# A change to a kernel

A Trainium2 kernel in raw Bass. Each change is traced through the code before it is run; then its result is given, and at the end why.

## The inputs

From the reference program:

~~~python
D_MODEL = 2048
BATCH = 1
SEQ = 512
DEPTH = 1
DEC_BATCH = 8
DEC_SEQ = 4
PAST_LEN = 2048
PAGE_SIZE = 128
N_HEADS = 8
HEAD_DIM = 128
ATTN_WIDTH = N_HEADS * HEAD_DIM
N_KV_HEADS = 2
GROUP = N_HEADS // N_KV_HEADS
KV_WIDTH = N_KV_HEADS * HEAD_DIM
IDX_HEADS = 16
IDX_DIM = 64
TOPK_MAX = 256
QBLOCK = 128
ROPE_THETA = 10000.0
CONV_WIDTH = D_MODEL - ATTN_WIDTH
CONV_KERNEL = 31
D_FF = -(-8 * D_MODEL // (3 * 256)) * 256
EPS = 1e-6
SPLIT_SIZES = (ATTN_WIDTH, KV_WIDTH, KV_WIDTH, IDX_HEADS * IDX_DIM, IDX_DIM, IDX_HEADS, 2 * CONV_WIDTH)
IN_WIDTH = sum(SPLIT_SIZES)
kernel_name = 'dsa_conformer_hybrid_step'
_gather_rows = jax.vmap(lambda rows, idx: rows[idx])
_drawn_inputs = setup_inputs
def setup_inputs(seed: int = 0) -> dict:
    key = jax.random.key(seed)
    ks = jax.random.split(key, 20)
    f32 = jnp.float32
    n_pages = PAST_LEN // PAGE_SIZE
    n_pool = (DEC_BATCH * n_pages * 5) // 4
    def nrm(k, shape, s):
        return jax.random.normal(k, shape, f32) * s
    page_table = jax.random.permutation(ks[6], n_pool)[:DEC_BATCH * n_pages].reshape(DEC_BATCH, n_pages).astype(jnp.int32)
    return {
        'x_prompt': nrm(ks[0], (BATCH, SEQ, D_MODEL), 1.0),
        'x_sample': nrm(ks[1], (DEC_BATCH, DEC_SEQ, D_MODEL), 1.0),
        'cache_k': nrm(ks[2], (DEPTH, n_pool, PAGE_SIZE, N_KV_HEADS, HEAD_DIM), 1.0),
        'cache_v': nrm(ks[3], (DEPTH, n_pool, PAGE_SIZE, N_KV_HEADS, HEAD_DIM), 1.0),
        'cache_idx_k': nrm(ks[4], (DEPTH, n_pool, PAGE_SIZE, IDX_DIM), 1.0),
        'state_conv': nrm(ks[5], (DEPTH, DEC_BATCH, CONV_KERNEL - 1, CONV_WIDTH), 0.5),
        'page_table': page_table,
        'norm_attn': 1.0 + nrm(ks[7], (DEPTH, D_MODEL), 0.05),
        'w_in': nrm(ks[8], (DEPTH, D_MODEL, IN_WIDTH), D_MODEL ** -0.5),
        'conv_dw': nrm(ks[9], (DEPTH, CONV_KERNEL, CONV_WIDTH), CONV_KERNEL ** -0.5),
        'conv_dw_bias': nrm(ks[10], (DEPTH, CONV_WIDTH), 0.02),
        'conv_ln_g': 1.0 + nrm(ks[11], (DEPTH, CONV_WIDTH), 0.05),
        'conv_ln_b': nrm(ks[12], (DEPTH, CONV_WIDTH), 0.02),
        'w_out': nrm(ks[13], (DEPTH, D_MODEL, D_MODEL), D_MODEL ** -0.5),
        'norm_ffn': 1.0 + nrm(ks[14], (DEPTH, D_MODEL), 0.05),
        'w_gate': nrm(ks[15], (DEPTH, D_MODEL, D_FF), D_MODEL ** -0.5),
        'w_up': nrm(ks[16], (DEPTH, D_MODEL, D_FF), D_MODEL ** -0.5),
        'w_down': nrm(ks[17], (DEPTH, D_FF, D_MODEL), D_FF ** -0.5),
        'norm_final': 1.0 + nrm(ks[18], (D_MODEL,), 0.05),
    }
def setup_inputs(seed=0):
    import zlib
    import numpy as np
    out = dict(_drawn_inputs(seed))
    spreads = {}
    factors = {'conv_dw_bias': 3.185, 'conv_ln_b': 6.484}
    for name, (base, spread) in spreads.items():
        noise = np.random.default_rng([zlib.crc32(name.encode()), seed]).standard_normal(out[name].shape)
        drawn = base * np.exp(spread * noise) if base else spread * noise
        out[name] = __import__('jax').numpy.asarray(drawn.astype(out[name].dtype))
    for name, factor in factors.items():
        out[name] = (out[name] * factor).astype(out[name].dtype)
    return out
~~~

## The kernel

This version passes the check below. Parts that the changes do not touch are left out, as marked.

~~~python
from contextlib import ExitStack, contextmanager
import numpy as np
import concourse.bass as bass
from concourse import mybir
F32 = mybir.dt.float32
F32R = mybir.dt.float32r
BF16 = mybir.dt.bfloat16
I32 = mybir.dt.int32
ALU = mybir.AluOpType
ACT = mybir.ActivationFunctionType
AX = mybir.AxisListType
P = 128
D = 2048
SEQ = 512
B, T = 8, 4
NS = B * T
NT = SEQ + NS
HALF = NT // 2
KT = D // P
NH, NKV, HD = 8, 2, 128
GRP = NH // NKV
IH, ID = 16, 64
PAST, PAGE = 2048, 128
NPG = PAST // PAGE
CW_, CK = 1024, 31
CT = CW_ // P
DFF = 5632
EPS = 1e-6
KP_, KS_ = min(256, SEQ // 4), min(256, (PAST + T) // 4)
INVALID, TAKEN, MASKED = -3.0e38, -3.3e38, -1.0e30
ISCALE = float(ID) ** -0.5 * float(IH) ** -0.5
ASCALE = float(HD) ** -0.5
# ... lines 33 to 39 stand in the diff
RING = 4
IB = 4
SLOTS, RSLOTS = 16, 12
SPP = 2
# ... lines 44 to 46 left out
P_QI = 0
P_U = P_QI + 4
P_Q = P_U + 8
P_K = P_Q + 4
P_V = P_K + 1
P_OUT = P_V + 1
P_FFN = P_OUT + KT // 2
P_CH = CJ + KT // 2
P_ALL = P_FFN + CH * P_CH
M_U, M_OUT, M_FFN, M_ALL = 2 * P_U + 1, 2 * P_OUT + 1, 2 * P_FFN + 1, 2 * P_ALL + 1
NCONST = 14
SEG = PAST // 4
SGW = SEG + NS
RB = 32
NB = SGW // RB
PAD = 16
NSK = PAST + NS
SW = [P * (i + 1) for i in range(4)]
SO = [0, 0, 256, 640]
BO = [0, 128, 384, 768]
# ... lines 67 to 70 left out
        self.fill = p + (2 + q) // RING + 1
        self.first = isinstance(p, int) and self.n < RING
class Chain:
    def __init__(self, eng, sem):
        self.eng, self.sem, self.n, self.reg = eng, sem, 0, 0
    def link(self, ins):
        ins.then_inc(self.sem, 1)
        self.n += 1
        self.eng.wait_ge(self.sem, self.n + self.reg)
# ... lines 80 to 87 left out
def build(nc, a, o):
    with ExitStack() as ctx:
        def sem(name):
            return ctx.enter_context(nc.semaphore(name))
        base = -(-nc.sbuf_base // 32) * 32
        ctx.enter_context(nc.sbuf_tensor("fence", [P, 53194], F32))
        def at(name, shape, dt, offset):
            return nc.alloc_sbuf_tensor_at(name, shape, dt, offset=base + offset)
# ... lines 96 to 101 left out
        ident = at("ident", [P, P], F32, C0)
# ... lines 103 to 107 left out
        S0 = C0 + 2816
# ... lines 109 to 112 left out
        biasP = at("biasP", [P, 1280], BF16, S0 + 31040)
# ... lines 114 to 118 left out
        kiT = at("kiT", [P, NT], F32, S0 + 47552)
        scP = at("scP", [P, 1152], F32, S0 + 49728)
        scS = at("scS", [P, SGW], F32, S0 + 54336)
# ... lines 122 to 129 left out
        R0 = S0 + 62656
# ... lines 131 to 135 left out
        rowselF = at("rowselF", [P, 2, P], F32, R0 + 24576)
        causF = at("causF", [P, P], F32, R0 + 25600)
# ... lines 138 to 140 left out
        vecA = at("vecA", [16, P], F32, S0 + 30208)
        cwN = at("cwN", [CK, CW_], F32, S0 + 26112)
        diag = at("diag", [P, 5, P], F32, S0 + 45376)
        idxN = at("idxN", [P, IB, NPG, ID], F32, R0)
# ... lines 145 to 150 stand in the diff
        hsel = at("hsel", [IH, P], F32, S0 + 30080)
        tsel = at("tsel", [P, NS], F32, S0 + 30592)
        tailm = at("tailm", [NS, NS], F32, S0 + 30720)
        rt = at("rt", [P, NT], F32, R0 + 23936)
        gbuf = at("gbuf", [P, SEQ + CK - 1 + B * (CK - 1 + T)], F32, R0)
        y = at("y", [P, CT, NT], F32, R0 + 3264)
        ga = at("ga", [P, NT], F32, R0 + 20672)
        sg = at("sg", [P, NT], F32, R0 + 22848)
        tg = at("tg", [P, P], F32, R0 + 26112)
        stN = at("stN", [120, 2, CW_], F32, S0)
        stT = at("stT", [P, CT, B * (CK - 1)], F32, S0 + 8192)
        cout = at("cout", [CK - 1 + NS, CW_], F32, S0 + 26880)
        tapS = at("tapS", [P, B, T, CK], F32, S0 + 17408)
        y2 = at("y2", [P, SEQ], F32, S0 + 21760)
        tap = at("tap", [P, 2, SEQ], F32, S0 + 49728)
        vT = at("vT", [P, NKV, NT], F32, S0 + 49728)
        kN = at("kN", [P, 5, 256], F32, S0 + 38848)
        mu = at("mu", [P, NT], F32, S0 + 21760)
        rl = at("rl", [P, NT], F32, S0 + 23936)
        sq = at("sq", [P, 2, NT], F32, S0 + 49728)
        pP = at("pP", [P, 3, SEQ], F32, S0 + 36672)
        pPT = at("pPT", [P, 2, 4, P], F32, S0 + 42816)
        ring_pages = at("ring_pages", [P, RSLOTS, 4, 256], F32, 0)
        own_pages = at("own_pages", [P, SLOTS - RSLOTS, 4, 256], F32, R0)
        late_pages = at("late_pages", [P, 4, 4, 256], F32, S0)
        kpT = [at("kpT0", [P, 2, NKV, 512], F32, R0 + 16384), at("kpT1", [P, 2, NKV, 512], F32, S0 + 54336)]
# ... lines 177 to 193 left out
        page = at("page", [P, B * NPG], I32, R0 + 27136)[64:65, :]
        m8 = at("m8", [P, 4, 8], F32, S0 + 36416)
        ps = ctx.enter_context(nc.psum_tensor("ps", [P, 8, 512], F32))
# ... lines 197 to 199 left out
        s_ev = sem("s_ev")
# ... lines 201 to 208 left out
        s_dve, s_pool = sem("s_dve"), sem("s_pool")
        s_wt, s_wtc = sem("s_wt"), sem("s_wtc")
        s_is, s_ir, s_ia = sem("s_is"), sem("s_ir"), sem("s_ia")
        s_caus = sem("s_caus")
        s_page = sem("s_page")
        s_ik = [sem(f"s_ik{i}") for i in range(IB)]
        s_iks = [sem(f"s_iks{i}") for i in range(IB)]
        s_it, s_ic = sem("s_it"), sem("s_ic")
        s_dt, s_dr, s_hs, s_xs = sem("s_dt"), sem("s_dr"), sem("s_hs"), sem("s_xs")
        s_st, s_stt, s_stc = sem("s_st"), sem("s_stt"), sem("s_stc")
        s_sg, s_conv, s_tg, s_tt, s_co = sem("s_sg"), sem("s_conv"), sem("s_tg"), sem("s_tt"), sem("s_co")
        s_tap, s_add = sem("s_tap"), sem("s_add")
        s_smul, s_ssum = sem("s_smul"), sem("s_ssum")
        s_topk = sem("s_topk")
        s_bias = sem("s_bias")
# ... lines 224 to 256 left out
        ic = a["cache_idx_k"][0]
        NPOOL = ic.shape[0]
        block = ctx.enter_context(nc.Block())
        def halves(ap):
            return ap.rearrange("p (h n) -> p h n", h=2)
# ... lines 262 to 270 left out
        def pv_bank(kv):
            rows = ps[:, (4, 7)[kv], 0:P].rearrange("p (b v g t) -> p b v g t", b=4, v=NKV, g=GRP)
            return rows[:, :, kv, :, :].rearrange("p b g t -> p g b t")
        def mixed(x, kv, g):
            c0 = SEQ + 4 * T * g
            return x[:, GRP * kv:GRP * kv + GRP, c0:c0 + 4 * T].rearrange("p g (b t) -> p g b t", b=4)
        def rows_out(eng, dst, src, last, width, sem_done):
            eng.copy(dst[:, 0:4, :], src.rearrange("p (i d) -> p i d", i=4))
            eng.copy(dst[0:NS, 4, :], last).then_inc(sem_done, 1)
# ... lines 280 to 292 stand in the diff
            s = n % SLOTS if n < 48 else n - 44
            return ring_pages[:, s, :, :] if s < RSLOTS else own_pages[:, s - RSLOTS, :, :]
        def turned_keys(q, kv):
# ... lines 296 to 298 left out
        def page_numbers(eng, g, k0, k1):
            at0 = [64 * g + NPG * (m % 4) + 4 * (m // 4) for m in range(16)]
            return [[eng.value_load(page[0:1, p + k:p + k + 1], min_val=0, max_val=NPOOL - 1) for k in range(k0, k1)]
                    for p in at0]
        def page_chunks(eng, k0, k1, landed, late):
            eng.wait_ge(s_page, 16)
            numbers = page_numbers(eng, 0, k0, k1)
            eng.wait_ge(s_mm, 2 * M_OUT)
            for n in list(range(48)) + list(range(60, 64)) + list(range(48, 60)):
                g, v = n // 32, n // 16 % 2
                if n == 32:
                    numbers = page_numbers(eng, 1, k0, k1)
                if n == RSLOTS:
                    eng.wait_ge(s_mix, CT)
                if SLOTS <= n < 48:
                    eng.wait_ge(s_chunk, 2 * (n - SLOTS + 1))
                elif 48 <= n < 60:
                    eng.wait_ge(s_chunk, 2 * (n - 12 + 1))
                for k in range(k0, k1):
                    eng.dma_start(page_slot(n)[:, k, :],
                                  (kc, vc)[v][bass.ds(numbers[n % 16][k - k0], 1), :, :].rearrange("a s d -> (a s) d")
                                  ).then_inc(landed[n % SLOTS] if n < 60 else late, 16)
        @block.sync
        def _(sp):
            def load(u, src, k=UK, cols=P):
                if not u.first:
                    sp.wait_ge(s_lo, u.n - RING + 1)
                sp.dma_start(raw[:, u.slot, 0:k, 0:cols], src).then_inc(s_raw[u.slot], 16)
            def col(w, c, hf):
                return w[:, UK * hf:UK * hf + UK, bass.ds(c, P)]
            sp.dma_start(ident[:, :], a["c_ident"]).then_inc(s_vec, 16)
            sp.dma_start(vecA[:, :], a["norm_attn"][0].rearrange("(k p) -> k p", p=P)).then_inc(s_vec, 16)
            for i in range(5):
                sp.dma_start(xN[i][0:tok[i], :], x_rows[i]).then_inc(s_xn[i], 16)
            sp.wait_ge(s_xn[3], 16)
# ... lines 334 to 338 left out
            with sp.Fori(1, 4) as i:
                for q in range(4):
                    load(Unit(P_QI + i, q), col(w_in, COL_QI + 256 * i + P * (q // 2), q % 2))
            def conv_input(i):
                for q in range(4):
# ... lines 344 to 351 stand in the diff
                for q in range(4):
                    load(Unit(P_Q + i, q), col(w_in, COL_Q + 256 * i + P * (q // 2), q % 2))
            for q in range(8):
                load(Unit(P_K, q), col(w_in, COL_K + P * (q // 2), q % 2))
            page_chunks(sp, 0, SPP, s_pg, s_late)
            def residual(i, s):
                sp.dma_start(xTr[:, s, :], xT_dram[:, bass.ds(2 * i + s, 1), :].rearrange("p a n -> p (a n)")
                             ).then_inc(s_xr[s], 16)
            sp.wait_ge(s_chunk, 2 * 36)
            for q in range(4):
                load(Unit(P_OUT, q), col(w_out, P * (q // 2), (1 - q, q % 2)[q // 2]))
            sp.wait_ge(s_sp[0], 32)
            sp.wait_ge(s_sp[1], 32)
            sp.wait_ge(s_gl, 4)
            for s in range(2):
                residual(0, s)
            with sp.Fori(1, 8) as i:
                for q in range(4):
                    load(Unit(P_OUT + i, q), col(w_out, 256 * i + P * (q // 2), q % 2))
                    if q % 2:
                        sp.wait_ge(s_ev, M_OUT + 2 * i + q // 2 - 1)
                        residual(i, q // 2)
            sp.dma_start(gfN[:, :], a["norm_final"].rearrange("(k p) -> k p", p=P)).then_inc(s_gf, 16)
# ... lines 375 to 385 left out
            for i in range(5):
                dst = o["y_prompt"][0][P * i:P * i + P, :] if i < 4 else o["y_sample"].rearrange("b t d -> (b t) d")
                for half, done, n in ((0, s_ya, 2 * i + 4), (1, s_yd, 2 * i + 2)):
                    sp.wait_ge(done, n)
                    sp.dma_start(dst[:, D // 2 * half:D // 2 * half + D // 2],
                                 yo[0:tok[i], i, D // 2 * half:D // 2 * half + D // 2]).then_inc(s_yo, 16)
            sp.wait_ge(s_yo, 160)
            sp.wait_ge(s_kio, 32)
            sp.wait_ge(s_cvo, 48)
            sp.wait_ge(s_ko, 32)
            sp.wait_ge(s_vo, 32)
        @block.gpsimd
        def _(pool):
# ... lines 399 to 403 left out
            pool.dma_start(page, a["page_table"].rearrange("(o b) n -> o (b n)", o=1)).then_inc(s_page, 16)
            nc.gpsimd.memset(ones[:, :], 1.0).then_inc(s_pool, 1)
            nc.gpsimd.memset(qpad[:, :, :, :], 0.0).then_inc(s_pool, 1)
            nc.gpsimd.memset(stat[:, :], EPS).then_inc(s_pool, 1)
# ... lines 408 to 413 left out
                pool.wait_ge(s_xe, 5 * (kb + 1))
                pool.dma_start(xT_dram[:, 4 * kb:4 * kb + 4, :], xT[:, kb % 2, :, :]).then_inc(s_sp[kb % 2], 16)
            pool.wait_ge(s_xl, 20)
# ... lines 417 to 433 stand in the diff
            pool.wait_ge(s_wtc, 2)
            pool.dma_start(stN[:, :, :], a["state_conv"][0].rearrange("(a b) s c -> (b s) a c", a=2)).then_inc(s_st, 16)
            pool.dma_start(o["conv_sample"][0][:, 0:CK - 1 - T, :], a["state_conv"][0][:, T:CK - 1, :]
# ... lines 437 to 441 left out
            def tap_sums(c, a0, a1):
                for k in range(max(a0, 1), a1):
                    n = (NA - 1) * c + k
                    pool.wait_ge(s_tap, NA * c + k + 1)
                    if k >= 2:
                        pool.wait_ge(s_add, n - 1)
                    nc.gpsimd.tensor_tensor(y2[:, :], y2[:, :], tap[:, (k - 1) % 2, :], ALU.add).then_inc(s_add, 1)
            def sampled_products(c):
                pool.wait_ge(s_tg, c + 1)
                if not (isinstance(c, int) and c == 0):
                    pool.wait_ge(s_ssum, 2 * c)
                for t in range(T):
                    nc.gpsimd.tensor_tensor(tapS[:, :, t, :], gs[:, :, t:t + CK], cw[:, bass.ds(c, 1), :].to_broadcast(
                        [P, B, CK]), ALU.mult).then_inc(s_smul, 1)
            pool.wait_ge(s_lo, 4 * P_U + 6)
            for q in range(4):
                low(Unit(P_U, 4 + q))
# ... lines 459 to 467 left out
            pool.wait_ge(s_co, CT)
# ... lines 469 to 471 left out
            def lows(p):
# ... lines 473 to 480 left out
            for c in range(CT):
                nc.gpsimd.tensor_tensor(y[:, c, :], y[:, c, :], rl[:, :], ALU.mult).then_inc(s_yn, 1)
# ... lines 483 to 492 left out
        def _(act):
# ... lines 494 to 504 left out
            act.wait_ge(s_pool, 3)
            act.wait_ge(s_ct, 1)
            nc.scalar.copy(vec[:, 0:16], ps[:, 0, 0:16]).then_inc(s_cc, 1)
# ... lines 508 to 534 left out
            nc.scalar.copy(vec[:, 16:56], ps[:, 4, 0:40]).then_inc(s_cc, 1)
            nc.scalar.copy(cw[:, :, :], ps[:, 5, 0:CT * CK].rearrange("p (c k) -> p c k", c=CT)).then_inc(s_cc, 1)
            for q in range(4, 6):
                hi(Unit(-1, 2 + q))
            def hi4(p):
                for q in range(4):
# ... lines 541 to 546 stand in the diff
                    act.wait_ge(s_is, n + 1)
                    if n >= 2:
                        act.wait_ge(s_ia, n - 1)
                    nc.scalar.activation(rel[:, n % 2, 0:SW[i]], ps[:, 4 + n % 4, 0:SW[i]], ACT.Relu).then_inc(s_ir, 1)
                    n += 1
            act.wait_ge(s_nt, 1)
            act.wait_ge(s_xl, 20)
# ... lines 554 to 576 stand in the diff
            def state_rows(c):
                act.wait_ge(s_tt, c + 1)
                nc.scalar.copy(cout[:, bass.ds(c * P, P)], ps[0:CK - 1 + NS, 6, 0:P]).then_inc(s_co, 1)
            def tap_products(c, a0, a1):
                for k in range(a0, a1):
                    if k >= 3:
                        act.wait_ge(s_add, (NA - 1) * c + k - 2)
                    if k == 0:
                        dst = y2[:, :]
                    else:
                        dst = tap[:, (k - 1) % 2, :]
                    nc.scalar.activation(dst, gbuf[:, ND + k:ND + k + SEQ], ACT.Copy,
                                         scale=cw[:, bass.ds(c, 1), ND + k]).then_inc(s_tap, 1)
            def conv_highs(i):
                act.wait_ge(s_tg, i)
                if not (isinstance(i, int) and i == 1):
                    act.wait_ge(s_conv, CN * (i - 1))
                for q in range(4):
                    tap_products(i - 1, NA * q // 4, NA * (q + 1) // 4)
                    hi(Unit(P_U + i, 4 + q))
            def conv_step(i):
                conv_highs(i)
                sigmoid_gate(M_U + 2 * i + 1)
# ... lines 600 to 625 left out
            act.wait_ge(s_ysl, CT)
            act.wait_ge(s_mm, 2 * M_OUT)
            for c in range(CT):
                nc.scalar.copy(xhi[:, 8 + c, :], y[:, c, :]).then_inc(s_yh, 1)
# ... lines 630 to 760 left out
        def _(dve):
            ve = nc.vector
            ch = Chain(dve, s_dve)
# ... lines 764 to 767 left out
            def x_low(n):
                kb, i = divmod(n, 5)
                dve.wait_ge(s_xh, n + 1)
                dst = (slice(None), slice(4 * kb, 4 * kb + 4), slice(P * i, P * i + tok[i]))
# ... lines 772 to 823 left out
            def rope(dst, slot, m, before, cos, sin, width):
# ... lines 825 to 827 left out
                for p0 in range(0, P, r):
                    q0 = p0 + r if p0 // r % 2 == 0 else p0 - r
                    ins = ve.tensor_tensor(rt2[p0:p0 + r], acc(slot, q0, q0 + r), sin[p0:p0 + r], ALU.mult)
                ins.then_inc(s_ev, 1)
                dve.wait_ge(s_ev, m + 1)
                ve.tensor_tensor(dst, dst, rt2, ALU.add).then_inc(s_proj, 1)
            def pair(p, first, second, mid=None, lows=True):
                if lows:
                    lo(Unit(p, 4))
                    lo(Unit(p, 5))
                dve.wait_ge(s_mm, 4 * p + 4)
                first()
                if mid:
                    mid()
                if lows:
                    lo(Unit(p, 6))
                    lo(Unit(p, 7))
                dve.wait_ge(s_mm, 4 * p + 6)
                second()
# ... lines 847 to 854 left out
            ve.tensor_scalar(wiP[:, :, :], ps[:, 7, 0:64].rearrange("p (i h) -> p i h", i=4), ISCALE, None, ALU.mult
                             ).then_inc(s_wtc, 1)
            dve.wait_ge(s_wtc, 1)
            n = 0
            for i in range(1, 4):
                for hh in range(IH):
                    dve.wait_ge(s_ir, n + 1)
                    dst = scP[:, SO[i]:SO[i] + SW[i]]
                    if hh == 0:
                        ve.tensor_scalar(dst, rel[:, n % 2, 0:SW[i]], wiP[:, i, 0:1], None, ALU.mult).then_inc(s_ia, 1)
                    else:
                        dve.wait_ge(s_ia, n)
                        ve.scalar_tensor_tensor(dst, rel[:, n % 2, 0:SW[i]], wiP[:, i, hh:hh + 1], dst,
# ... lines 868 to 879 stand in the diff
                r = slice(64 * par, 64 * par + 64)
                for b in range(B):
                    last = ve.scalar_tensor_tensor(wsel[r, b, par, T * b:T * b + T], ps[r, 7, T * b:T * b + T],
                                                   ISCALE, tsel[r, T * b:T * b + T], ALU.mult, ALU.mult)
            last.then_inc(s_wtc, 1)
# ... lines 885 to 892 stand in the diff
                for i in range(1, 4):
# ... lines 894 to 912 stand in the diff
            def taps(c, k0, k1):
                for k in range(k0, k1):
                    wk = cw[:, bass.ds(c, 1), k]
                    if k == 0:
                        ve.tensor_scalar(even_taps, gbuf[:, 0:SEQ], wk, vec[:, bass.ds(32 + c, 1)], ALU.mult, ALU.add
                                         ).then_inc(s_conv, 1)
                    elif k == 1:
                        ve.tensor_scalar(odd_taps, gbuf[:, 1:1 + SEQ], wk, None, ALU.mult).then_inc(s_conv, 1)
                    else:
                        dst = odd_taps if k % 2 else even_taps
                        dve.wait_ge(s_conv, CN * c + k - 1)
                        ve.scalar_tensor_tensor(dst, gbuf[:, k:k + SEQ], wk, dst, ALU.mult, ALU.add
                                                ).then_inc(s_conv, 1)
            def convolved(c):
                taps(c, ND // 2, ND)
                ys = y[:, bass.ds(c, 1), SEQ:NT].rearrange("p a n -> p (a n)")
                dve.wait_ge(s_smul, T * c + T)
                ve.reduce_sum(ys, tapS[:, :, :, :].rearrange("p b t k -> p (b t) k"), AX.X).then_inc(s_ssum, 1)
                dve.wait_ge(s_ssum, 2 * c + 1)
                ve.tensor_scalar(ys, ys, vec[:, bass.ds(32 + c, 1)], None, ALU.add).then_inc(s_ssum, 1)
                yp = y[:, bass.ds(c, 1), 0:SEQ].rearrange("p a n -> p (a n)")
                dve.wait_ge(s_conv, CN * c + ND)
                dve.wait_ge(s_add, (NA - 1) * c + NA - 1)
                ve.tensor_tensor(yp, odd_taps, y2[:, :], ALU.add).then_inc(s_conv, 1)
                dve.wait_ge(s_conv, CN * c + ND + 1)
                ve.tensor_tensor(yp, even_taps, yp, ALU.add).then_inc(s_conv, 1)
            def gated(c):
                if not (isinstance(c, int) and c == 0):
                    dve.wait_ge(s_conv, CN * c)
                ve.tensor_copy(gs[:, :, 0:CK - 1], stT[:, bass.ds(c, 1), :].rearrange("p a (b s) -> p (a b) s", b=B))
                dve.wait_ge(s_sg, c + 1)
                ve.tensor_tensor(gbuf[:, CK - 1:CK - 1 + SEQ], ga[:, 0:SEQ], sg[:, 0:SEQ], ALU.mult)
                ch.link(ve.tensor_tensor(gs[:, :, CK - 1:], ga[:, SEQ:].rearrange("p (b t) -> p b t", b=B),
                                         sg[:, SEQ:].rearrange("p (b t) -> p b t", b=B), ALU.mult))
                if not (isinstance(c, int) and c == 0):
                    dve.wait_ge(s_tt, c)
                ve.tensor_copy(tg[:, 0:CK - 1], gbuf[:, SEQ:SEQ + CK - 1])
                ve.tensor_copy(tg[:, CK - 1:CK - 1 + NS].rearrange("p (b t) -> p b t", b=B), gs[:, :, CK - 1:]).then_inc(s_tg, 1)
            def plain(dst, slot):
                ve.tensor_tensor(dst, acc(slot), rs2, ALU.mult).then_inc(s_ev, 1)
            def topk_sample(first, rounds):
                with dve.Fori(0, rounds) as r:
                    topk_round(first + r)
            def topk_round(r):
                ve.max(m8[:, 0, :], scS[:, :]).then_inc(s_topk, 1)
                dve.wait_ge(s_topk, T0 + 2 * r + 1)
                ve.tensor_copy(tops[:, bass.ds(8 * r, 8)], m8[:, 0, :])
                ve.match_replace(scS[:, :], m8[:, 0, :], scS[:, :], TAKEN).then_inc(s_topk, 1)
                topk_waits(T0 + 2 * r + 2)
            def pair_lists():
                for s in range(1, 4):
                    last = ve.tensor_copy(lists[:, s - 1, :], tops[NS * s:NS * s + NS, :])
# ... lines 965 to 975 left out
            def cut_value():
# ... lines 977 to 980 left out
                for s in range(1, 4):
                    last = ve.tensor_copy(vn[NS * s:NS * s + NS, 0:1], vn[0:NS, 0:1])
# ... lines 983 to 989 left out
            def running_counts(k):
                d = 1 << k
                src, dst = cum[k % 2], cum[1 - k % 2]
                ch.link(ve.tensor_tensor(dst[:, :, PAD:], src[:, :, PAD:], src[:, :, PAD - d:PAD + RB - d], ALU.add))
            def block_counts():
                ch.link(ve.tensor_copy(blk[:, 0, PAD:], cum[1][:, :, PAD + RB - 1]))
                for k in range(5):
                    d = 1 << k
                    src, dst = blk[:, k % 2, :], blk[:, 1 - k % 2, :]
                    ch.link(ve.tensor_tensor(dst[:, PAD:], src[:, PAD:], src[:, PAD - d:PAD + NB - d], ALU.add))
            def segment_needs():
                for s in range(3):
                    last = ve.tensor_copy(sel4[:, s:s + 1], blk[NS * s:NS * s + NS, 1, PAD + NB - 1:PAD + NB])
# ... lines 1003 to 1005 left out
                for s in range(4):
                    last = ve.tensor_copy(vn[NS * s:NS * s + NS, 1:2], need4[:, s:s + 1])
                ch.link(last)
            def chosen_bias():
                rank, mark = cum[1][:, :, PAD:], cum[0][:, :, PAD:]
                keys = scK[:, :].rearrange("p (b n) -> p b n", b=NB)
                ch.link(ve.tensor_tensor(rank, rank, blk[:, 1, PAD - 1:PAD - 1 + NB].unsqueeze(2).to_broadcast([P, NB, RB]),
                                         ALU.add))
                ch.link(ve.tensor_scalar(rank, rank, vn[:, 1:2], None, ALU.is_le))
                ch.link(ve.scalar_tensor_tensor(mark, keys, vn[:, 0:1], rank, ALU.is_equal, ALU.mult))
                ch.link(ve.scalar_tensor_tensor(rank, keys, vn[:, 0:1], mark, ALU.is_gt, ALU.max))
# ... lines 1017 to 1038 stand in the diff
            topk_sample(R1, 4)
            R1 += 4
            rope_pair(P_Q + 1, qT, 2, 11, c1, s1, HD, lows=False)
            topk_sample(R1, 2)
            R1 += 2
            dve.wait_ge(s_sums, 2)
            ve.tensor_scalar(halves(mu[:, :]), ps[:, 6:8, 0:HALF], 1.0 / CW_, None, ALU.mult).then_inc(s_mu, 1)
# ... lines 1046 to 1054 stand in the diff
                pair_lists()
                sort_lists(128)
            def first_counts():
                equal_marks()
# ... lines 1059 to 1063 left out
            rope_pair(P_Q + 3, qT, 6, 15, c1, s1, HD, mid=join_lists, lows=False)
# ... lines 1065 to 1076 left out
            for kv in range(NKV):
                last = ve.tensor_copy(
                    qpad[:, :, kv, 16 * kv:16 * kv + 16].rearrange("p b (g t) -> p g b t", g=GRP),
                    qT[:, GRP * kv:GRP * kv + GRP, SEQ:NT].rearrange("p g (b t) -> p g b t", b=B))
            last.then_inc(s_qp, 1)
            for x in range(32 + 4):
                if x < 32:
# ... lines 1084 to 1090 left out
                    ve.tensor_scalar(stat[:, 24 + x % 4:25 + x % 4], stat[:, 36 + x % 4:37 + x % 4], -ASCALE, None,
                                     ALU.mult).then_inc(s_nm, 1)
# ... lines 1093 to 1164 left out
            def ffn_dve(c, last):
# ... lines 1166 to 1179 left out
                def add(j, s):
# ... lines 1181 to 1212 left out
        def _(pe):
# ... lines 1214 to 1232 left out
            def pair(p):
                tile(p, 0)
                tile(p, 1)
            pe.wait_ge(s_vec, 16 * 2)
            te.transpose(ps[:, 0, 0:16], vecA[:, :], ident[0:16, 0:16]).then_inc(s_ct, 1)
# ... lines 1238 to 1251 left out
            for kb in range(4):
# ... lines 1253 to 1258 left out
                if kb == 2:
                    pe.wait_ge(s_pool, 1)
# ... lines 1261 to 1267 left out
                    te.transpose(ps[:, 4, 0:40], vecN[:, :], ident[0:40, 0:40])
                    for c in range(CT):
                        ins = te.transpose(ps[:, 5, CK * c:CK * c + CK], cwN[:, P * c:P * c + P], ident[0:CK, 0:CK])
                    ins.then_inc(s_ct, 1)
            tile(P_QI, 1)
            with pe.Fori(1, 4) as i:
                pair(P_QI + i)
            pe.wait_ge(s_proj, 1)
# ... lines 1276 to 1281 stand in the diff
            for i in range(1, 4):
                for hh in range(IH):
                    if n >= 4:
                        pe.wait_ge(s_ir, n - 3)
                    p0 = 64 * (hh % 2)
                    te.matmul(ps[:, 4 + n % 4, 0:SW[i]], qT[p0:p0 + 64, hh // 2, P * i:P * i + P],
                              kiT[p0:p0 + 64, 0:SW[i]], start=True, stop=True).then_inc(s_is, 1)
                    n += 1
            pe.wait_ge(s_ir, 3 * IH)
            for i in range(4):
                te.transpose(ps[:, 4, ID * i:ID * i + ID], kiT[0:64, P * i:P * i + P], ident[0:64, 0:64])
# ... lines 1293 to 1344 stand in the diff
            def new_state(c):
                pe.wait_ge(s_tg, c + 1)
                if not (isinstance(c, int) and c == 0):
                    pe.wait_ge(s_co, c)
                te.transpose(ps[:, 6, 0:P], tg[:, :], ident[:, :]).then_inc(s_tt, 1)
            pair(P_U)
            with pe.Fori(1, CT) as i:
                tile(P_U + i, 0)
# ... lines 1353 to 1358 left out
            pe.wait_ge(s_conv, CN * CT)
            pe.wait_ge(s_ssum, 2 * CT)
            pe.wait_ge(s_co, CT)
# ... lines 1362 to 1367 left out
            for c in range(CT):
# ... lines 1369 to 1372 left out
                ins.then_inc(s_sqm, 1) if c < CT - 1 else ins.then_inc(s_sums, 1)
# ... lines 1374 to 1438 left out
            for g in range(2):
# ... lines 1440 to 1442 left out
                for c in range(5):
                    w = SEG if c < 4 else NS
                    r0, c0 = NS * min(c, 3), SEG * (c // 4)
# ... lines 1446 to 1474 left out
                for c in range(4):
# ... lines 1476 to 1485 left out
                    for k in range(4):
                        for b in range(4):
                            ins = te.matmul(ps[32 * b:32 * b + 32, 7, 0:256], pST[:, 4 * c + k, 32 * b:32 * b + 32],
                                            page_slot(n0 + b)[:, k, :], start=(c == 0 and k == 0), stop=False,
                                            skip_group_check=True)
# ... lines 1491 to 1568 left out
def constants():
# ... lines 1570 to 1572 left out
    for n, width in ((0, HD), (2, ID)):
        half = width // 2
# ... lines 1575 to 1606 left out
~~~

## The check

Each version is built for the chip and then run in the instruction-level simulator with its race detector on. The run must end, and the outputs must be finite and agree with the reference within bounds. A version can fail by a data race, a semaphore race, a deadlock, NaN or inf, wrong values, a read of memory that it has not written, or a refusal by the build. The simulator fills memory that was never written with NaN and refuses most reads of bytes that still belong to an earlier tile.

## Change 1, to the kernel above

~~~diff
--- before.py
+++ after.py
@@ -33,7 +33,7 @@
 COL_Q, COL_K, COL_V, COL_QI, COL_KI = 0, 1024, 1280, 1536, 2560
 COL_U = COL_KI + ID + IH
 KIW = ID + IH
-EARLY = 12
+FIRST = 11
 NA = 10
 ND = CK - NA
 CN = ND + 2
@@ -145,6 +145,8 @@
         idxT = at("idxT", [P, 2, NPG // 2, P], F32, R0 + 16384)
         kiN = at("kiN", [P, 5, ID], F32, R0 + 24576)
         rel = at("rel", [P, 2, 512], F32, S0 + 17408)
+        relI = [rel, at("rel1", [P, 2, 512], F32, S0 + 54336)]
+        relT = at("relT", [64, B, NS], F32, R0 + 25856)
         wT = at("wT", [IH, NT], F32, S0 + 21760)
         qiS = at("qiS", [P, B, 2, IH, T], F32, S0 + 23936)
         wsel = at("wsel", [P, B, 2, NS], F32, S0 + 28032)
@@ -280,13 +282,21 @@
         def store_rows(eng, prompt, sample, src, sem_done):
             eng.dma_start(prompt.rearrange("(i p) d -> p i d", p=P), src[:, 0:4, :]).then_inc(sem_done, 16)
             eng.dma_start(sample, src[0:NS, 4, :]).then_inc(sem_done, 16)
-        def index_pages(eng, b, g0, g1, landed):
-            if b >= IB:
-                eng.wait_ge(s_it, 2 * (b - IB + 1))
-            with eng.Fori(g0, g1) as g:
+        def index_pages(eng, b, landed):
+            with eng.Fori(0, NPG) as g:
                 pg = eng.value_load(page[0:1, bass.ds(b * NPG + g, 1)], min_val=0, max_val=NPOOL - 1)
                 eng.dma_start(idxN[:, b % IB, bass.ds(g, 1), :].rearrange("p a d -> p (a d)"),
                               ic[bass.ds(pg, 1), :, :].rearrange("a s d -> (a s) d")).then_inc(landed[b % IB], 16)
+        def index_numbers(eng, g0):
+            return [[eng.value_load(page[0:1, b * NPG + g:b * NPG + g + 1], min_val=0, max_val=NPOOL - 1)
+                     for g in range(g0, g0 + NPG // 2)] for b in range(IB, B)]
+        def late_index_pages(eng, numbers, g0, landed):
+            for b in range(IB, B):
+                eng.wait_ge(s_it, 2 * (b - IB + 1))
+                for g in range(NPG // 2):
+                    eng.dma_start(idxN[:, b % IB, g0 + g, :],
+                                  ic[bass.ds(numbers[b - IB][g], 1), :, :].rearrange("a s d -> (a s) d")
+                                  ).then_inc(landed[b % IB], 16)
         def page_slot(n):
             if n >= 60:
                 return late_pages[:, n - 60, :, :]
@@ -344,8 +354,8 @@
                     load(Unit(P_U + i, q), col(w_in, COL_U + P * i + CW_ * (q // 2), q % 2))
             conv_input(0)
             sp.wait_ge(s_page, 16)
-            for b in range(IB, B):
-                index_pages(sp, b, NPG // 2, NPG, s_iks)
+            numbers = index_numbers(sp, NPG // 2)
+            late_index_pages(sp, numbers, NPG // 2, s_iks)
             with sp.Fori(1, 8) as i:
                 conv_input(i)
             with sp.Fori(0, 4) as i:
@@ -417,17 +427,20 @@
             pool.wait_ge(s_ssq, 5)
             pool.wait_ge(s_caus, 1)
             pool.wait_ge(s_ct, 2)
+            nc.gpsimd.memset(wsel[:, :, :, :], 0.0).then_inc(s_pool, 1)
+            nc.gpsimd.memset(qiS[:, :, :, :, :], 0.0).then_inc(s_pool, 1)
             for dst, name in ((hsel, "c_hsel"), (tsel, "c_tsel"), (tailm, "c_tail")):
                 pool.dma_start(dst[:, :], a[name]).then_inc(s_const, 16)
             pool.wait_ge(s_page, 16)
-            for b in range(B):
-                index_pages(pool, b, 0, NPG if b < IB else NPG // 2, s_ik)
-                if b == IB - 1:
-                    pool.wait_ge(s_ia, 3 * IH)
-                    for i in range(1, 4):
-                        v = scP[:, SO[i] + SW[i] - P:SO[i] + SW[i]]
-                        nc.gpsimd.affine_select(out=v, in_=v, compare_op=ALU.is_ge, fill=INVALID, base=0,
-                                                pattern=[[-1, P]], channel_multiplier=1).then_inc(s_pool, 1)
+            for b in range(IB):
+                index_pages(pool, b, s_ik)
+            numbers = index_numbers(pool, 0)
+            pool.wait_ge(s_ia, 3 * IH)
+            for i in range(1, 4):
+                v = scP[:, SO[i] + SW[i] - P:SO[i] + SW[i]]
+                nc.gpsimd.affine_select(out=v, in_=v, compare_op=ALU.is_ge, fill=INVALID, base=0,
+                                        pattern=[[-1, P]], channel_multiplier=1).then_inc(s_pool, 1)
+            late_index_pages(pool, numbers, 0, s_ik)
             pool.wait_ge(s_nc, 1)
             store_rows(pool, o["idx_k_prompt"][0, 0], o["idx_k_sample"][0].rearrange("b t d -> (b t) d"), kiN, s_kio)
             pool.wait_ge(s_is, 3 * IH)
@@ -541,6 +554,19 @@
                     hi(Unit(p, 4 + q))
             with act.Fori(0, 4) as i:
                 hi4(P_QI + i)
+            def keys_turned(b, g):
+                act.wait_ge(s_it, 2 * b + g + 1)
+                if b >= 2:
+                    act.wait_ge(s_dt, 2 * (b - 1) + 1)
+                nc.scalar.copy(idxT[:, b % 2, 4 * g:4 * g + 4, :], ps[:, g, :].rearrange("p (k n) -> p k n", k=4)
+                               ).then_inc(s_ic, 1)
+            def relu_scores(b, c):
+                act.wait_ge(s_dt, 2 * b + c + 2)
+                if b >= 2:
+                    act.wait_ge(s_hs, 2 * (b - 1) + 1)
+                nc.scalar.activation(relI[b % 2][:, c, :], ps[:, (2, 6)[b % 2] + c, :], ACT.Relu).then_inc(s_dr, 1)
+            for g in range(2):
+                keys_turned(0, g)
             n = 0
             for i in range(1, 4):
                 for hh in range(IH):
@@ -554,23 +580,17 @@
             act.wait_ge(s_proj, 9)
             rows_out(nc.scalar, kiN, ps[:, 4, 0:4 * ID], ps[0:NS, 5, 0:ID], ID, s_nc)
             act.wait_ge(s_ia, 3 * IH)
+            act.wait_ge(s_dt, 1)
+            nc.scalar.activation(relT[:, :, :], ps[0:64, 6, 0:B * NS].rearrange("p (b n) -> p b n", b=B), ACT.Relu
+                                 ).then_inc(s_dr, 1)
             for b in range(B):
-                for g in range(2):
-                    act.wait_ge(s_it, 2 * b + g + 1)
-                    if b >= 2:
-                        act.wait_ge(s_dt, 3 * (b - 1))
-                    nc.scalar.copy(idxT[:, b % 2, 4 * g:4 * g + 4, :], ps[:, 5, :].rearrange("p (k n) -> p k n", k=4)
-                                   ).then_inc(s_ic, 1)
-                for c in range(3):
-                    n = 3 * b + c
-                    r, w = (P, 512) if c < 2 else (P // 2, NS)
-                    act.wait_ge(s_dt, n + 1)
-                    if n >= 2:
-                        act.wait_ge(s_hs, n - 1)
-                    nc.scalar.activation(rel[0:r, n % 2, 0:w], ps[0:r, 6 + n % 2, 0:w], ACT.Relu).then_inc(s_dr, 1)
+                for c in range(2):
+                    if b < B - 1:
+                        keys_turned(b + 1, c)
+                    relu_scores(b, c)
             for c in range(CT):
                 act.wait_ge(s_stt, c + 1)
-                nc.scalar.copy(stT[:, c, :], ps[:, 4 + c % 4, 0:240]).then_inc(s_stc, 1)
+                nc.scalar.copy(stT[:, c, :], ps[:, (6, 7, 0, 1)[c % 4], 0:240]).then_inc(s_stc, 1)
             def sigmoid_gate(m):
                 act.wait_ge(s_ev, m + 1)
                 nc.scalar.activation(sg[:, :], sg[:, :], ACT.Sigmoid).then_inc(s_sg, 1)
@@ -868,12 +888,12 @@
                                                 ALU.mult, ALU.add).then_inc(s_ia, 1)
                     n += 1
             dve.wait_ge(s_proj, 9)
-            ve.memset(wsel[:, :, :, :], 0.0)
-            ch.link(ve.memset(qiS[:, :, :, :, :], 0.0))
+            dve.wait_ge(s_pool, 5)
             for half in range(2):
                 for src in range(2):
-                    ve.tensor_copy(qiS[64 * half:64 * half + 64, :, half, src::2, :].rearrange("p b j t -> p j b t"),
+                    last = ve.tensor_copy(qiS[64 * half:64 * half + 64, :, half, src::2, :].rearrange("p b j t -> p j b t"),
                                    qT[64 * src:64 * src + 64, :, SEQ:NT].rearrange("p j (b t) -> p j b t", t=T))
+            last.then_inc(s_wtc, 1)
             dve.wait_ge(s_wt, 2)
             dve.wait_ge(s_const, 16 * NCONST)
             for par in range(2):
@@ -885,8 +905,7 @@
             def topk_waits(count):
                 dve.wait_ge(s_topk, count)
                 ve.tensor_copy(stat[:, 61:62], stat[:, 60:61])
-            dve.wait_ge(s_pool, 6)
-            with dve.Fori(0, KP_ // 8) as r:
+            def prompt_round(r):
                 for i in range(1, 4):
                     ve.max(m8[:, i, :], scP[:, SO[i]:SO[i] + SW[i]]).then_inc(s_topk, 1)
                 topk_waits(6 * r + 3)
@@ -894,19 +913,23 @@
                     v = scP[:, SO[i]:SO[i] + SW[i]]
                     ve.match_replace(v, m8[:, i, :], v, TAKEN).then_inc(s_topk, 1)
                 topk_waits(6 * r + 6)
-            for i in range(1, 4):
-                last = ve.tensor_scalar(biasP[:, BO[i]:BO[i] + SW[i]], scP[:, SO[i]:SO[i] + SW[i]],
-                                        0.5 * (INVALID + TAKEN), MASKED, ALU.is_gt, ALU.mult)
-            last.then_inc(s_bias, 1)
-            dve.wait_ge(s_hs, 3 * B)
+            def prompt_bias():
+                for i in range(1, 4):
+                    last = ve.tensor_scalar(biasP[:, BO[i]:BO[i] + SW[i]], scP[:, SO[i]:SO[i] + SW[i]],
+                                            0.5 * (INVALID + TAKEN), MASKED, ALU.is_gt, ALU.mult)
+                last.then_inc(s_bias, 1)
+            dve.wait_ge(s_pool, 8)
+            with dve.Fori(0, FIRST) as r:
+                prompt_round(r)
+            dve.wait_ge(s_hs, 2 * B + 1)
             ve.memset(scS[0:3 * NS, SEG:SGW], INVALID)
             for s in range(4):
                 rows = scS[NS * s:NS * s + NS, 0:SEG].rearrange("p (k r n) -> p k r n", r=2, n=P)
                 for par in range(2):
-                    ve.tensor_copy(rows[:, :, par, :],
-                                   ps[NS * par:NS * par + NS, s // 2, 256 * (s % 2):256 * (s % 2) + 256].rearrange(
-                                       "p (k n) -> p k n", k=2))
-            ch.link(ve.tensor_tensor(scS[3 * NS:P, SEG:SGW], ps[0:NS, 4, 0:NS], tailm[:, :], ALU.add))
+                    r0 = 2 * NS * (s // 2) + NS * par
+                    ve.tensor_copy(rows[:, :, par, :], ps[r0:r0 + NS, 4, 256 * (s % 2):256 * (s % 2) + 256].rearrange(
+                        "p (k n) -> p k n", k=2))
+            ch.link(ve.tensor_tensor(scS[3 * NS:P, SEG:SGW], ps[0:NS, 5, 0:NS], tailm[:, :], ALU.add))
             ch.link(ve.tensor_copy(scK[:, :], scS[:, :]))
             ve.memset(gbuf[:, 0:CK - 1], 0.0).then_inc(s_xs, 1)
             even_taps, odd_taps = ps[:, 4, 0:SEQ], ps[:, 5, 0:SEQ]
@@ -1017,22 +1040,28 @@
                 dve.wait_ge(s_cvo, 48)
                 ve.tensor_scalar(biasS[:, :].rearrange("p (b n) -> p b n", b=NB), rank, 0.5, MASKED, ALU.is_lt, ALU.mult
                                  ).then_inc(s_bias, 1)
-            def u_step(c, conv):
+            T0 = 6 * (KP_ // 8)
+            def u_step(c):
                 pair(P_U + c, lambda: plain(halves(ga[:, :]), 0), lambda: plain(halves(sg[:, :]), 1),
-                     mid=(lambda: taps(c - 1, 0, ND // 2)) if conv else None, lows=False)
-                if conv:
-                    convolved(c - 1)
+                     mid=lambda: taps(c - 1, 0, ND // 2), lows=False)
+                convolved(c - 1)
                 gated(c)
-                topk_round(EARLY + c)
-            T0 = 6 * (KP_ // 8)
-            topk_sample(0, EARLY)
+                for k in range(2):
+                    topk_round(2 * c - 2 + k)
+            def prompt_rounds(r0, r1):
+                for r in range(r0, r1):
+                    prompt_round(r)
             dve.wait_ge(s_stc, CT)
             dve.wait_ge(s_kio, 32)
             ch.link(ve.memset(tg[:, :], 0.0))
-            u_step(0, False)
+            pair(P_U, lambda: plain(halves(ga[:, :]), 0), lambda: plain(halves(sg[:, :]), 1),
+                 mid=lambda: prompt_rounds(FIRST, FIRST + 2), lows=False)
+            gated(0)
+            prompt_rounds(FIRST + 2, KP_ // 8)
+            prompt_bias()
             with ch.loop(1, CT, 1) as c:
-                u_step(c, True)
-            R1 = EARLY + CT
+                u_step(c)
+            R1 = 2 * CT - 2
             dve.wait_ge(s_tg, CT)
             rope_pair(P_Q, qT, 0, 9, c1, s1, HD, mid=lambda: taps(CT - 1, 0, ND // 2), lows=False)
             convolved(CT - 1)
@@ -1046,9 +1075,7 @@
             topk_sample(R1, 2)
             R1 += 2
             rope_pair(P_Q + 2, qT, 4, 13, c1, s1, HD, lows=False)
-            topk_sample(R1, 4)
-            R1 += 4
-            assert R1 == KS_ // 8
+            topk_sample(R1, KS_ // 8 - R1)
             dve.wait_ge(s_sqrt, 2)
             ve.reciprocal(rl[:, :], rl[:, :]).then_inc(s_rl, 1)
             def join_lists():
@@ -1276,6 +1303,21 @@
             for i in range(4):
                 ins = te.transpose(ps[:, 7, IH * i:IH * i + IH], wT[:, P * i:P * i + P], ident[0:IH, 0:IH])
             ins.then_inc(s_wt, 1)
+            def turn(b, g):
+                if g == 0:
+                    pe.wait_ge(s_ik[b % IB], 16 * (NPG if b < IB else NPG + NPG // 2))
+                    if b >= IB:
+                        pe.wait_ge(s_iks[b % IB], 16 * (NPG // 2))
+                if b:
+                    pe.wait_ge(s_ic, 2 * (b - 1) + g + 1)
+                for k in range(4):
+                    q = 8 * g + 2 * k
+                    ins = te.transpose(ps[:, g, P * k:P * k + P],
+                                       idxN[:, b % IB, q:q + 2, :].rearrange("p a d -> p (a d)"), ident[:, :])
+                ins.then_inc(s_it, 1)
+            pe.wait_ge(s_ev, M_U - 1)
+            for g in range(2):
+                turn(0, g)
             pe.wait_ge(s_proj, 9)
             pe.wait_ge(s_wtc, 1)
             n = 0
@@ -1293,52 +1335,47 @@
             te.transpose(ps[0:NS, 5, 0:ID], kiT[0:64, SEQ:NT], ident[0:64, 0:64]).then_inc(s_nt, 1)
             pe.wait_ge(s_const, 16 * NCONST)
             te.matmul(ps[:, 7, 0:NS], hsel[:, :], wT[:, SEQ:NT], start=True, stop=True).then_inc(s_wt, 1)
+            def scores(b, c):
+                pe.wait_ge(s_ic, 2 * b + c + 1)
+                if b:
+                    pe.wait_ge(s_dr, (2 * (b - 2) + c + 2) if b >= 2 else 1)
+                te.matmul(ps[:, (2, 6)[b % 2] + c, :], qiS[:, b, :, :, :].rearrange("p r h t -> p (r h t)"),
+                          idxT[:, b % 2, 4 * c:4 * c + 4, :].rearrange("p k n -> p (k n)"),
+                          start=True, stop=True).then_inc(s_dt, 1)
+            def head_sums(b):
+                pe.wait_ge(s_dr, 2 * b + 3)
+                for c in range(2):
+                    te.matmul(ps[64 * c:64 * c + 64, 4, :], wsel[:, b, :, :].rearrange("p r n -> p (r n)"),
+                              relI[b % 2][:, c, :], start=(b == 0), stop=(b == B - 1), skip_group_check=True
+                              ).then_inc(s_hs, 1)
             pe.wait_ge(s_nc, 1)
             pe.wait_ge(s_ev, M_U)
             pe.wait_ge(s_wtc, 2)
-            def head_sum(n):
-                b, c = divmod(n, 3)
-                pe.wait_ge(s_dr, n + 1)
-                if c < 2:
-                    te.matmul(ps[0:2 * NS, c, :], wsel[:, b, :, :].rearrange("p r n -> p (r n)"), rel[:, n % 2, :],
-                              start=(b == 0), stop=(b == B - 1)).then_inc(s_hs, 1)
+            for b in range(B):
+                ins = te.matmul(ps[0:64, 6, NS * b:NS * b + NS], qiS[0:64, b, 0, :, :].rearrange("p h t -> p (h t)"),
+                                kiT[0:64, SEQ:NT], start=True, stop=True)
+            ins.then_inc(s_dt, 1)
+            for b in range(B):
+                for c in range(2):
+                    if b < B - 1:
+                        turn(b + 1, c)
+                    scores(b, c)
+                if b == 0:
+                    pe.wait_ge(s_wtc, 3)
+                    pe.wait_ge(s_dr, 1)
+                    for t in range(B):
+                        ins = te.matmul(ps[0:NS, 5, 0:NS], wsel[0:64, t, 0, :], relT[:, t, :], start=(t == 0),
+                                        stop=(t == B - 1))
+                    ins.then_inc(s_hs, 1)
                 else:
-                    te.matmul(ps[0:NS, 4, 0:NS], wsel[0:64, b, 0, :], rel[0:64, n % 2, 0:NS],
-                              start=(b == 0), stop=(b == B - 1)).then_inc(s_hs, 1)
-            for b in range(B):
-                pe.wait_ge(s_ik[b % IB], 16 * (NPG if b < IB else NPG + NPG // 2))
-                if b >= IB:
-                    pe.wait_ge(s_iks[b % IB], 16 * (NPG // 2))
-                for g in range(2):
-                    if b or g:
-                        pe.wait_ge(s_ic, 2 * b + g)
-                    for k in range(4):
-                        q = 8 * g + 2 * k
-                        ins = te.transpose(ps[:, 5, P * k:P * k + P],
-                                           idxN[:, b % IB, q:q + 2, :].rearrange("p a d -> p (a d)"), ident[:, :])
-                    ins.then_inc(s_it, 1)
-                pe.wait_ge(s_ic, 2 * b + 2)
-                for c in range(3):
-                    n = 3 * b + c
-                    if n >= 2:
-                        pe.wait_ge(s_dr, n - 1)
-                    if c < 2:
-                        te.matmul(ps[:, 6 + n % 2, :], qiS[:, b, :, :, :].rearrange("p r h t -> p (r h t)"),
-                                  idxT[:, b % 2, 4 * c:4 * c + 4, :].rearrange("p k n -> p (k n)"),
-                                  start=True, stop=True).then_inc(s_dt, 1)
-                    else:
-                        te.matmul(ps[0:64, 6 + n % 2, 0:NS], qiS[0:64, b, 0, :, :].rearrange("p h t -> p (h t)"),
-                                  kiT[0:64, SEQ:NT], start=True, stop=True).then_inc(s_dt, 1)
-                    if n >= 1:
-                        head_sum(n - 1)
-            head_sum(3 * B - 1)
+                    head_sums(b - 1)
+            head_sums(B - 1)
             pe.wait_ge(s_st, 16)
-            pe.wait_ge(s_xs, 1)
             for c in range(CT):
                 if c >= 4:
                     pe.wait_ge(s_stc, c - 3)
                 for half in range(2):
-                    ins = te.transpose(ps[:, 4 + c % 4, 120 * half:120 * half + 120], stN[:, half, P * c:P * c + P],
+                    ins = te.transpose(ps[:, (6, 7, 0, 1)[c % 4], 120 * half:120 * half + 120], stN[:, half, P * c:P * c + P],
                                        ident[0:120, 0:120])
                 ins.then_inc(s_stt, 1)
             pe.wait_ge(s_stc, CT)
~~~

### Trace

1. The hunks, in order.
   - `EARLY` goes and `FIRST = 11` arrives.
   - New buffers: `relI[1]` at S0+54336 and `relT` at R0+25856.
   - Index page loads are split. `late_index_pages` uses registers read beforehand, in SP and Pool.
   - Pool memsets `wsel` and `qiS`, so `s_pool` runs to 8.
   - ACT: `keys_turned` on banks 0/1, `relu_scores` on banks 2/3 and 6/7, one tail relu from bank 6, state copies from banks 6, 7, 0, 1.
   - DVE: an extra `s_wtc` step; the prompt top-k is cut into rounds; `s_hs` becomes 2B+1; `scS` is filled from banks 4/5; sampled rounds move into the loop.
   - PE: `turn`, `scores`, `head_sums`, the tail matmuls, and no `s_xs` wait.

2. Pool counts. ones, qpad and stat give 3, wsel 4, qiS 5, and three affine_selects give 8. DVE waits for 5 before the qiS copies and for 8 before the prompt rounds. `cwN` (S0+26112 to 30208) overlaps both memsets. Its transposes carry the second `s_ct` increment, and Pool waits for `s_ct` 2. Closed for that tile; other owners stand in left-out lines.

3. `s_wtc`: wiP is 1, the last qiS copy 2, wsel 3. PE waits for 2 before its matmuls on qiS and for 3 before the tail sums on wsel. DVE reads bank 7 for wsel, and PE first rewrites bank 7 in `scores(1, 1)`, which follows `pe.wait_ge(s_wtc, 3)`. Closed.

4. Early turning. PE waits for `s_ev` M_U-1 = 8, then writes banks 0/1. Only the last QI tile is then unread; which banks `acc` gives it is left out. `scores(0, c)` into banks 2/3 comes after `s_ev` 9. Pool issues pages 0..3 before `pool.wait_ge(s_ia, 3 * IH)`, so `turn(0, 0)` gets its 256 without waiting for the prompt scores. No cycle.

5. Main loop counts.
   - `s_it` for (b,g) is 2b+g+1. `turn(b+1,g)` waits for `s_ic` 2b+g+1, which is the copy of (b,g).
   - `s_dt`: the tail is 1 and `scores(b,c)` is 2b+c+2. `keys_turned(2, 0)` waits for 3 = `scores(0, 1)`, the last reader of idxT[0].
   - `s_dr`: the tail is 1 and relu (b,c) is 2b+c+2. `scores(2, 0)` waits for 2 = relu(0,0), the same bank 2. `scores(1, 0)` waits for 1, the tail relu of bank 6.
   - `s_hs`: the tail is 1 and `head_sums(b)` ends at 2b+3. `relu_scores(2, 0)` waits for 3, the end of `head_sums(0)`. The last value is 17 = 2B+1.
   - Trip b=3: `turn(4, 0)` needs s_ik[0] at 384 and s_iks[0] at 128. The late loads issue after `s_it` 2 and provide both.
   No deadlock.

6. Sums. `head_sums` puts c=0 in partitions 0..63 and c=1 in 64..127 of bank 4. Does the second `start` spoil the first? The Trainium skill's PSUM page says that first_mm clears the bank over only the written 32-partition quadrants, and these are separate. DVE reads r0 = 64*(s//2)+32*par, so s=3, par=1 gives rows 96..127, columns 256..511: the right block. The tail comes from bank 5, rows 0..31.

7. New memory. `relT` takes 1024 bytes, R0+25856 to 26880, after kiN's end and before `page` at 27136. It overlaps `tg` (26112 to 26624), cleared only after DVE has seen `s_hs` 17. `relI[1]` spans S0+54336 to 58432 and overlaps scS, which is also written only after 17. scP ends at exactly 54336. Closed.

8. State transposes in banks 6, 7, 0, 1. The last relu of banks 6/7 is covered by `s_dr` 17 in `head_sums(7)`, the last copy of banks 0/1 by `s_ic` 16 in `scores(7, 1)`. DVE meanwhile reads banks 4/5, so dropping the `s_xs` wait is harmless here.

9. Registers: 4*8 = 32 values per engine, the same number as one `page_numbers` call (16*2). Nothing printed shows a refusal.

10. Top-k placement. KP_ = min(256, 128) = 128, so there are 16 rounds: 0..10 first, 11 and 12 in the `mid` of the first pair, then `gated(0)`, then `prompt_rounds(FIRST + 2, KP_ // 8)` = 13, 14, 15 and `prompt_bias()`. All of these use `scP`, S0+49728 to 54336. Sampled rounds: 2c-2 and 2c-1 for c=1..7 make 0..13, R1 = 14; `s_topk` numbering continues at T0 = 96.

11. Who else uses scP's bytes now that it lives longer? `tap = at("tap", [P, 2, SEQ], F32, S0 + 49728)` covers S0+49728 to 53824. ACT writes it in `tap_products`: k=0 goes to y2, k=1 to `tap[:, 0, :]`, bytes 49728 to 51776, which are scP columns 0..511 (all of i=1 and part of i=2, SO = 0, 256).

12. Is that write ordered after `prompt_bias`? `conv_highs(1)` opens with `act.wait_ge(s_tg, i)`, i=1; its `s_conv` wait is skipped for i=1. `tap_products(0, 0, 2)` has no `s_add` wait for k below 3. `s_tg` becomes 1 at the last copy in `gated(0)`, which DVE issues before rounds 13..15. So no printed wait separates ACT's k=1 write from DVE's `ve.max` and `match_replace` on scP, or from the biasP read.
    Formerly all rounds and the bias preceded `gated(0)` in DVE order, so `s_tg` covered them. The diff adds no `s_bias` or `s_topk` wait to ACT. The call site of `conv_step` is left out, but `conv_highs` and `tap_products` are fully printed.

13. Timing. After `s_tg` 1, ACT needs about one 512-column activation before it writes tap. DVE has three rounds of six instructions plus the bias still to run. The overlap is expected on ordinary schedules, and it would also put convolution products among the scores. Later writes (k=2 to `tap[:, 1, :]`, scP columns 512..1023) lie on the same bytes.

14. Weighing. The index pipeline, its counts and its banks close. The open fault is scP against `tap`: ACT writes bytes that DVE still reads and rewrites, ordered by nothing printed. The race detector should meet it before wrong values are compared. The forecast is a data race in SBUF.

Verdict before the run: it fails with a data race (chance of passing: 10 in 100).

### Result

The version read memory that it had not written, or went out of bounds.

~~~text
RuntimeError: Attempt to read data for sbuf tensor scP_71 (id: 29) accessed memory that's potentially conflicting with
  - tap_121 (line 95, 
~~~

## Trying a fix

Steps 11 and 12 found this. The message, cut after "(line 95,", names a read of `scP_71` meeting bytes of `tap_121`: the rounds after `gated(0)` against ACT's first `tap` product. ACT needs a wait for `prompt_bias()`; waiting on `s_bias` keeps the new placement of rounds.

~~~diff
--- before.py
+++ after.py
@@ -602,4 +602,6 @@
                     if k >= 3:
                         act.wait_ge(s_add, (NA - 1) * c + k - 2)
+                    if k == 1:
+                        act.wait_ge(s_bias, 1)
                     if k == 0:
                         dst = y2[:, :]
~~~

The first increment of `s_bias` follows every prompt read and write of `scP` in DVE order, and every `tap` write comes after the k=1 wait. No cycle arises: rounds 13 to 15 and `prompt_bias()` wait only on `s_topk`, which DVE itself raises. A later `s_bias` increment follows the counted one. The risk left is a fault hidden behind this one, such as an overlap with `biasP` or with the moved sampled rounds in a left-out line. Chance of passing: 84 in 100.

The patched version passed the check.

The pass confirms that ordering ACT's `tap` writes after the prompt rounds and bias removes the refused read, and that the wait brings no deadlock; the patched version was not run on a chip. The patch cures the fault. It gives up an overlap: ACT's products from k=1 on, the `hi` units queued behind them and Pool's sums for tile 0 no longer run beside rounds 13 to 15 and `prompt_bias()`. The new places of the rounds are kept.

## Why change 1 failed

The deciding rule comes from the check: the simulator refuses most reads of bytes that belong to another tile. In the original kernel the whole prompt loop and the bias preceded `gated(0)` on DVE, so `s_tg` covered them.

A chip could be harmed as well (not run): the Trainium skill's overview calls unsynced concurrent access a real hazard, and no printed wait separates the engines here.

The trace in hindsight. Steps 10 to 13 reached the right pair, bytes and missing order. Step 14 went wrong: "The race detector should meet it before wrong values are compared." The step's forecast and the verdict of a data race named the wrong kind of failure too. Step 14 ranked the race only against wrong values and never tested the rule that the simulator "refuses most reads of bytes that still belong to an earlier tile".

The printed `at("scP", ...)` and `at("tap", ...)` lines give two names to one offset. With step 13's own estimate that DVE still has three rounds to run, they made a refused read at least as open as a reported race.

Step 13 counts "three rounds of six instructions". Each `prompt_round` raises `s_topk` six times, but it issues eight DVE instructions, because each of its two `topk_waits` calls adds a `tensor_copy`. The right count only makes the window longer.

Step 7 lists only `tg` as sharing bytes with `relT`. `causF` (R0+25600 to 26112) and `rt` (R0+23936 to 26112) do as well. The printed part of the message names neither, and the patched version passed with both overlaps in place.

To carry over. When a change moves the last reads or writes of a buffer past the semaphore increment that releases another engine, check every differently named tensor placed on those bytes. If the other engine writes its name before those reads, expect this simulator to refuse the read, and not only its race detector to object.
